# A change to a kernel

A Trainium2 kernel in raw Bass. Each change is traced through the code before it is run; then its result is given, and at the end why.

## The inputs

From the reference program:

~~~python
D_MODEL = 1024
BATCH = 1
SEQ = 256
DEPTH = 1
GRID_W = 64
CTX_LEN = 256
HEAD_DIM = 64
A_HEADS = 8
A_KV_HEADS = 2
A_GROUP = A_HEADS // A_KV_HEADS
A_WIDTH = A_HEADS * HEAD_DIM
B_HEADS = 4
B_V_DIM = 2 * HEAD_DIM
B_WIDTH = B_HEADS * B_V_DIM
N_BRANCH = 2
A_Q_COLS = A_HEADS * HEAD_DIM
A_KV_COLS = A_KV_HEADS * HEAD_DIM
B_QK_COLS = B_HEADS * 2 * HEAD_DIM
IN_SPLIT = [A_Q_COLS, A_KV_COLS, A_KV_COLS, B_QK_COLS, B_QK_COLS, B_WIDTH, D_MODEL, D_MODEL]
IN_COLS = sum(IN_SPLIT)
IN_OFFSETS = [int(v) for v in np.cumsum(IN_SPLIT)[:-1]]
ROPE_THETA = 10000.0
AXIS_PAIRS = HEAD_DIM // 4
Q_BLOCK = 128
N_EXPERTS = 32
TOP_K = 4
D_EXPERT = D_MODEL
SWIGLU_LIMIT = 7.0
SWIGLU_ALPHA = 1.702
MOE_BLOCK = 128
N_MOD = 6
EPS = 1e-6
SUBLN_EPS = 1e-5
DEPTH_2 = 2
N_MIXERS = 4
F32 = jnp.float32
OUT_SCALE = 0.5
A_HEADS_2 = 4
A_DQK = 128
A_DV = 256
A_CHUNK = 64
A_IN = 2 * A_HEADS_2 * A_DQK + 2 * A_HEADS_2 * A_DV + 2 * A_HEADS_2
B_HEADS_2 = 8
B_DH = 128
B_BLOCK = 256
def setup_inputs(seed=0):
    out = dict(first_inputs(seed))
    for name, value in second_inputs(seed + 1).items():
        if name != "x":
            out[name + "_2"] = value
    return out
def setup_inputs(seed=0):
    import zlib
    import numpy as np
    out = dict(_drawn_inputs(seed))
    spreads = {}
    factors = {'norm_attn': 4.703,
     'q_norm_a': 8.0,
     'k_norm_a': 8.0,
     'q_norm_b': 7.121,
     'k_norm_b': 7.069,
     'lambda_q1': 4.512,
     'lambda_q2': 8.0,
     'lambda_k2': 4.711,
     'subln_b': 4.081,
     'router_b': 4.101,
     'b_gate': 8.0,
     'b_up': 8.0,
     'b_down': 8.0,
     'norm_mix_2': 4.642,
     'norm_ffn_2': 5.021,
     'a_g_out_2': 8.0,
     'b_g_q_2': 8.0,
     'b_g_k_2': 8.0}
    for name, (base, spread) in spreads.items():
        noise = np.random.default_rng([zlib.crc32(name.encode()), seed]).standard_normal(out[name].shape)
        drawn = base * np.exp(spread * noise) if base else spread * noise
        out[name] = jnp.asarray(drawn.astype(out[name].dtype))
    for name, factor in factors.items():
        out[name] = (out[name] * factor).astype(out[name].dtype)
    return out
~~~

## The kernel

This version passes the check below. Parts that the changes do not touch are left out, as marked.

~~~python
from contextlib import ExitStack
import math
import numpy as np
import concourse.bass as bass
import concourse.mybir as mybir
F32 = mybir.dt.float32
I32 = mybir.dt.int32
ALU = mybir.AluOpType
ACT = mybir.ActivationFunctionType
AX = mybir.AxisListType.X
T = 256
D = 1024
KT = 8
NE = 32
EPS = 1e-6
NEG = -1e30
LAM_INIT = 0.8 - 0.6 * math.exp(0.0)
DFF = 2816
FK = DFF // 128
SLOT = 4096
NSLOT = 6
CAP = 64
LIMIT = CAP
ARENA = 21248
PCOL = {}
_at = 0
for _name, _n in (("norm_attn", 8), ("qna", 1), ("kna", 1), ("qnb", 1), ("knb", 1), ("subln", 1),
                  ("norm_mlp", 8), ("c2", 16), ("b_ada", 96), ("b_gate", 256), ("b_up", 256),
                  ("norm_mix", 16), ("norm_ffn", 16), ("a_g_out", 8), ("gq", 1), ("gk", 1),
                  ("lam", 4), ("bi", 1), ("bf", 1)):
    PCOL[_name] = _at
    _at += _n
NP = _at
CCOL = {}
_at = 0
for _name, _n in (("ident", 128), ("ones", 128), ("blk", 128), ("r1", 128), ("r2", 128), ("swp", 128),
                  ("cos1", 256), ("sin1", 256), ("mask0", 256), ("mask1", 256), ("inv", 1), ("iota", 128)):
    CCOL[_name] = _at
    _at += _n
NCC = _at
def shape_constants():
    c = np.zeros((128, NCC), np.float32)
    def put(name, a):
        c[:, CCOL[name]:CCOL[name] + a.shape[1]] = a
    i = np.arange(128)
    put("ident", np.eye(128, dtype=np.float32))
    put("ones", np.ones((128, 128), np.float32))
    put("blk", (i[:, None] // 64 == i[None, :] // 64).astype(np.float32))
    r = np.zeros((128, 128), np.float32)
    r[i[1::2], i[0::2]] = -1.0
    r[i[0::2], i[1::2]] = 1.0
    put("r1", r)
    r = np.zeros((128, 128), np.float32)
    r[i[16:32], i[0:16]] = -1.0
    r[i[0:16], i[16:32]] = 1.0
    put("r2", r)
    put("swp", ((i[:, None] + 64) % 128 == i[None, :]).astype(np.float32))
    n = np.arange(T)
    inv = (1.0 / (np.float32(10000.0) ** (np.arange(16, dtype=np.float32) / np.float32(16)))).astype(np.float32)
    ang = np.concatenate([(n // 64).astype(np.float32)[:, None] * inv,
                          (n % 64).astype(np.float32)[:, None] * inv], axis=1)
    pair = (i % 64) // 2
    put("cos1", np.cos(ang.astype(np.float64)).astype(np.float32).T[pair])
    put("sin1", np.sin(ang.astype(np.float64)).astype(np.float32).T[pair])
    for q in range(2):
        put(f"mask{q}", np.where(n[None, :] <= i[:, None] + 128 * q, 0.0, NEG).astype(np.float32))
    iv = np.zeros(128, np.float32)
    half = (np.float32(500000.0) ** (-np.arange(16, dtype=np.float32) * np.float32(2.0 / 32))).astype(np.float32)
    iv[0:16] = half
    iv[16:32] = half
    put("inv", iv[:, None])
    put("iota", np.tile(np.arange(128, dtype=np.float32) % CAP, (128, 1)))
    return c
class Queue:
    def __init__(self, sem):
        self.sem, self.n, self.items, self.met = sem, 0, [], {}
    def _waits(self, needs):
        top = {}
        def walk(x):
            if x is None:
                return
            if isinstance(x, list):
                for y in x:
                    walk(y)
                return
            k = id(x[0])
            if x[1] > self.met.get(k, 0) and x[1] > top.get(k, (None, 0))[1]:
                top[k] = x
# ... lines 89 to 93 left out
    def __call__(self, fn, *needs):
        self.n += 1
        self.items.append((self._waits(needs), fn, self.sem, 1))
        return (self.sem, self.n)
    def dma(self, fn, sem, count, *needs):
        self.items.append((self._waits(needs), fn, sem, 16))
        return (sem, count)
    def last(self):
        return (self.sem, self.n)
    def wait(self, *needs):
        self.items.append((self._waits(needs), None, None, 0))
    def replay(self, eng):
        self.play(eng, self.items)
# ... lines 107 to 121 left out
class Ring:
    def __init__(self, aps):
        self.aps, self.free = aps, [(k, []) for k in range(len(aps))]
    def take(self):
        assert self.free, "no buffer of the ring is free"
        k, readers = self.free.pop(0)
        return k, self.aps[k], readers
    def give(self, k, *readers):
        self.free.append((k, list(readers)))
def pipeline(gens, width):
    gens, active = list(gens), []
    while gens or active:
        if gens and len(active) < width:
            active.append(gens.pop(0))
        still = []
        for g in active:
            try:
                next(g)
                still.append(g)
            except StopIteration:
                pass
        active = still
def build(nc, A, stage=99):
    with ExitStack() as ctx:
        def sb(name, shape, dt=F32):
            return ctx.enter_context(nc.sbuf_tensor(name, shape, dt))
        def sem(name):
            return ctx.enter_context(nc.semaphore(name))
# ... lines 150 to 161 left out
        PS = [ctx.enter_context(nc.psum_tensor(f"ps{i}", [128, 512], F32)) for i in range(8)]
# ... lines 163 to 166 left out
        def C(name, w=128, p=128):
            return con[0:p, CCOL[name]:CCOL[name] + w]
        def P(name, j=0, w=1, p=128):
            return par[0:p, PCOL[name] + j:PCOL[name] + j + w]
        nld = [0]
        def load(dst, src):
            nld[0] += 16
            act.dma(lambda e: e.dma_start(dst, src), s_ld, nld[0])
        at = [0]
        def alloc(cols, p=128):
            a = arena[0:p, at[0]:at[0] + cols]
            at[0] += cols
            assert at[0] <= ARENA, at[0]
            return a
        def alloc3(k, n, p=128):
            return alloc(k * n, p).rearrange("p (k n) -> p k n", k=k)
        smat = [0]
        def tiny(cols, p=128):
            a = small[0:p, smat[0]:smat[0] + cols]
            smat[0] += cols
            assert smat[0] <= 640, smat[0]
            return a
        def phase():
            ends = [pe.last(), dve.last(), act.last(), pool.last()]
            for q in (pe, dve, act, pool):
                q.wait(ends)
            at[0] = 0
            smat[0] = 0
# ... lines 195 to 204 left out
        ld = (s_ld, nld[0])
        slot_n = [0] * NSLOT
        slots = Ring([ringt[:, i, :] for i in range(NSLOT)])
        class Slot:
            def __init__(self, key, src, k, n):
                self.key = key
                self.k, ap, free = slots.take()
                self.ap = ap[:, 0:k * n].rearrange("p (k n) -> p k n", k=k)
                slot_n[self.k] += 16
                dst = self.ap
                self.tok = sp.dma(lambda e: e.dma_start(dst, src), s_slot[self.k], slot_n[self.k], free)
            def done(self, *toks):
                slots.give(self.k, *toks)
        early = []
        def wcols(w, c0, n=512, k0=0, k=8, ahead=False):
            key = (w.tensor.name, w.offset, c0, n, k0, k)
            if early and not ahead:
                assert early[0].key == key, (early[0].key, key)
                return early.pop(0)
            slot = Slot(key, w.rearrange("(k p) n -> p k n", p=128)[:, k0:k0 + k, c0:c0 + n], k, n)
            if ahead:
                early.append(slot)
            return slot
        queues = [pe, dve, act, pool, sp]
        def fork(flag, t_flag, limit, within, beyond, extra):
# ... lines 230 to 254 left out
            return end
        bank = Ring([p[:, :] for p in PS])
        def mms(out, pairs, *needs):
            pairs = list(pairs)
            def go(e):
                for i, (l, r) in enumerate(pairs):
                    m = e.matmul(out, l, r, start=i == 0, stop=i == len(pairs) - 1, skip_group_check=True)
                return m
            return pe(go, *needs)
        def tt(q, out, a, b, op, *needs):
            return q(lambda e: e.tensor_tensor(out, a, b, op), *needs)
        def ts(q, out, a, s1, s2, op0, op1, *needs):
            if op1 is None:
                return q(lambda e: e.tensor_scalar(out, a, s1, None, op0), *needs)
            return q(lambda e: e.tensor_scalar(out, a, s1, s2, op0, op1), *needs)
        def stt(out, a, s, b, op0, op1, *needs, acc=None):
            if acc is None:
                return dve(lambda e: e.scalar_tensor_tensor(out, a, s, b, op0, op1), *needs)
            return dve(lambda e: e.scalar_tensor_tensor(out, a, s, b, op0, op1, accum_out=acc), *needs)
        def af(out, a, func, *needs, **kw):
            return act(lambda e: e.activation(out, a, func, **kw), *needs)
        def inv_rms(out, ss_ps, ss_tok, n, eps, free):
            a = ts(dve, out, ss_ps, 1.0 / n, eps, ALU.mult, ALU.add, ss_tok, free)
            b = af(out, out, ACT.Sqrt, a)
            c = dve(lambda e: e.reciprocal(out, out), b)
            return c, a
        def norm_full(src, src_tok, rs, sqb, free):
            s = af(sqb[:, :, :], src, ACT.Square, src_tok, free)
            b, ps, fr = bank.take()
            m = mms(ps[:, 0:T], [(C("ones"), sqb[:, k, :]) for k in range(KT)], s, ld, fr)
            t, used = inv_rms(rs, ps[:, 0:T], m, D, EPS, free)
            bank.give(b, used)
            return t
        hx = alloc3(KT, T)
        hc = ctxT
        sq = alloc3(KT, T)
        mod = sb("mod", [128, 96])
        sc2 = tiny(16)
        t_silu = af(sc2, P("c2", 0, 16), ACT.Silu, ld)
        c2 = sc2.rearrange("p (k t) -> p k t", t=2)
        mod_tok = []
        def ada():
            for s in range(12):
                w = wcols(A["w_ada"][0], 512 * s)
                b, ps, fr = bank.take()
                for j in range(4):
                    m = mms(ps[:, 2 * j:2 * j + 2], [(w.ap[:, k, 128 * j:128 * j + 128], c2[:, k, :]) for k in range(KT)],
                            w.tok, t_silu, fr)
                w.done(m)
                t = tt(dve, mod[:, 8 * s:8 * s + 8], ps[:, 0:8], P("b_ada", 8 * s, 8), ALU.add, m, ld)
                bank.give(b, t)
                mod_tok.append(t)
        ada()
        def M(part, k, who=0):
            j = 2 * (8 * part + k) + who
            return mod[:, j:j + 1]
        ga1 = tiny(16)
        gm1 = tiny(8)
        m3 = mod[:, :].rearrange("p (c k t) -> p c k t", c=6, t=2)
        for who in range(2):
            g = ga1.rearrange("p (t k) -> p t k", t=2)[:, who, :]
            t_g = stt(g, m3[:, 1, :, who], 1.0, P("norm_attn", 0, 8), ALU.add, ALU.mult, mod_tok[-1], ld)
        def modulated(src, dst, rs, t_rs, gcol, shcol, t_g, scr):
            for k in range(KT):
                n, buf, fr = scr.take()
                a = stt(buf[:, 0:T], src[:, k, :], gcol(k), rs, ALU.mult, ALU.mult, t_rs, t_g, fr)
                b = af(dst[:, k, :], buf[:, 0:T], ACT.Identity, a, bias=shcol(k))
                scr.give(n, b)
            return b
        scrA = [alloc(512) for _ in range(6)]
        scr = Ring(scrA)
        rsx = alloc(T)
        rsc = alloc(T)
        t_rsx = norm_full(xT[:, :, :], ld, rsx, sq, None)
        t_rsc = norm_full(ctxT[:, :, :], ld, rsc, sq, pe.last())
        t_hx = modulated(xT, hx, rsx, t_rsx, lambda k: ga1[:, k:k + 1], lambda k: M(0, k, 0), t_g, scr)
        t_hc = modulated(ctxT, hc, rsc, t_rsc, lambda k: ga1[:, 8 + k:9 + k], lambda k: M(0, k, 1), t_g, scr)
        lam = tiny(1)
        nlam = tiny(1)
        lamt = tiny(4)
        b, ps, fr = bank.take()
        t = tt(dve, lamt[0:64, 0:2], P("lam", 0, 2, 64), P("lam", 2, 2, 64), ALU.mult, ld)
        t = mms(ps[:, 0:2], [(C("ones")[0:64, :], lamt[0:64, 0:2])], t, ld, fr)
        t = af(lamt[:, 2:4], ps[:, 0:2], ACT.Exp, t)
        bank.give(b, t)
        t = tt(dve, lam, lamt[:, 3:4], lamt[:, 2:3], ALU.subtract, t)
        t_lam = ts(dve, nlam, lam, -LAM_INIT, None, ALU.add, None, t)
        def head_norm(ps, tok, b, n, gcol, blk, div, dst, rot=None, needs=None):
            ks, s, fs = scr.take()
            kq, q, fq = scr.take()
            t1 = af(s[:, 0:n], ps[:, 0:n], ACT.Square, tok, fs)
            b2, ps2, fr2 = bank.take()
            m = mms(ps2[:, 0:n], [(blk, s[:, 0:n])], t1, fr2)
            yield
            t2, used = inv_rms(s[:, n:2 * n] if n <= 256 else s[:, 0:n], ps2[:, 0:n], m, div, EPS, None)
            rs = s[:, n:2 * n] if n <= 256 else s[:, 0:n]
            bank.give(b2, used)
            if rot is None:
                t3 = stt(dst, ps[:, 0:n], gcol, rs, ALU.mult, ALU.mult, t2, needs)
                bank.give(b, t3)
                scr.give(ks, t3)
                scr.give(kq)
                yield t3
                return
            R, cs, sn, t_rot = rot
            t3 = stt(q[:, 0:n], ps[:, 0:n], gcol, rs, ALU.mult, ALU.mult, t2, fq)
            bank.give(b, t3)
            yield
# ... lines 363 to 379 left out
        T_ = {}
        def run(gen, key):
            for t in gen:
                if t is not None:
                    T_[key] = t
                yield
        def qk_chunk(w, col, rhs, t_rhs, gcol, dst, rot, key, last=False):
            b, ps, fr = bank.take()
            m = mms(ps[:, 0:T], [(w.ap[:, k, col:col + 128], rhs[:, k, :]) for k in range(KT)], w.tok, t_rhs, fr)
            if last:
                w.done(m)
            yield
            yield from run(head_norm(ps, m, b, T, gcol, C("blk"), 64, dst, rot), key)
        W_in = A["w_in"][0]
        w0 = wcols(W_in, 0)
        w1 = wcols(W_in, 512)
        def v_tok(w, c0, n, rhs_tiles, dst, key, done=None):
            for j, (h, tk, q) in enumerate(rhs_tiles):
                b, ps, fr = bank.take()
                m = mms(ps[:, 0:n], [(h[:, k, 128 * q:128 * q + 128], w.ap[:, k, c0:c0 + n]) for k in range(KT)], w.tok, tk, fr)
                T_[key, j] = af(dst(j), ps[:, 0:n], ACT.Copy, m)
                bank.give(b, T_[key, j])
            return m
        four = [(hx, t_hx, 0), (hx, t_hx, 1), (hc, t_hc, 0), (hc, t_hc, 1)]
        pipeline([qk_chunk(w0, 128 * c, hx, t_hx, P("qna"), qa[:, c, :], rot1, ("qa", c), c == 3) for c in range(4)], 2)
        pipeline([qk_chunk(w1, 0, hx, t_hx, P("kna"), kA[:, 0:T], rot1, ("ka", 0)),
                  qk_chunk(w1, 0, hc, t_hc, P("kna"), kA[:, T:2 * T], None, ("ka", 1)),
                  qk_chunk(w1, 256, hx, t_hx, P("qnb"), qb[:, 0, :], rot1, ("qb", 0)),
                  qk_chunk(w1, 384, hx, t_hx, P("qnb"), qb[:, 1, :], rot1, ("qb", 1))], 2)
        m = v_tok(w1, 128, 128, four, lambda j: va[:, j, :], "va")
        w1.done(m)
        b, ps, fr = bank.take()
        m = mms(ps, [(C("swp"), kA)], T_["ka", 0], T_["ka", 1], fr)
        T_["kS"] = af(kS, ps, ACT.Copy, m)
        bank.give(b, T_["kS"])
        w2 = wcols(W_in, 1024)
        w3 = wcols(W_in, 1536)
        w4 = wcols(W_in, 2048)
        gens = [qk_chunk(w2, 0, hx, t_hx, P("qnb"), qb[:, 2, :], rot1, ("qb", 2)),
                qk_chunk(w2, 128, hx, t_hx, P("qnb"), qb[:, 3, :], rot1, ("qb", 3))]
        for c in range(4):
            w, col = (w2, 256 + 128 * c) if c < 2 else (w3, 128 * (c - 2))
            gens.append(qk_chunk(w, col, hx, t_hx, P("knb"), kb[:, c, 0:T], rot1, ("kb", c, 0)))
            gens.append(qk_chunk(w, col, hc, t_hc, P("knb"), kb[:, c, T:2 * T], None, ("kb", c, 1), c == 1))
        pipeline(gens, 2)
        m = v_tok(w3, 256, 256, four, lambda j: vb[:, j, 0:256], "vb0")
        w3.done(m)
        m = v_tok(w4, 0, 256, four, lambda j: vb[:, j, 256:512], "vb1")
        m_w4 = m
        yaT = alloc3(4, T)
        ybT = alloc3(4, T)
        PT = Ring([alloc3(4, T), sq[:, 0:4, :]])
        smcol = sb("smcol", [128, 256])
        smn = [0]
        def smc():
            smn[0] = (smn[0] + 1) % 64
            return smcol[:, 4 * smn[0]:4 * smn[0] + 4]
        def softmax(qap, kap, n, scale, tq, mask=None):
            b, ps, fr = bank.take()
            m = mms(ps[:, 0:n], [(qap, kap)], tq, fr)
            yield
            st = smc()
            src = ps[:, 0:n]
            kp, p, fp = scr.take()
            if mask is not None:
                m = tt(dve, p[:, 0:n], ps[:, 0:n], mask, ALU.add, m, fp)
                bank.give(b, m)
                src = p[:, 0:n]
            t = dve(lambda e: e.tensor_reduce(st[:, 0:1], src, AX, ALU.max), m)
            t = ts(dve, st[:, 1:2], st[:, 0:1], -scale, None, ALU.mult, None, t)
            t = af(p[:, 0:n], src, ACT.Exp, t, fp, bias=st[:, 1:2], scale=scale, accum_out=st[:, 2:3])
            if mask is None:
                bank.give(b, t)
            yield
            t = dve(lambda e: e.reciprocal(st[:, 3:4], st[:, 2:3]), t)
            yield (kp, p, st, t)
        def turn(p, tp, n, pt, qt, ftok):
            b, ps, fr = bank.take()
            def go(e):
                for j in range(n // 128):
                    mm = e.transpose(ps[:, 128 * j:128 * j + 128], p[:, 128 * j:128 * j + 128], C("ident"))
                return mm
            m = pe(go, tp, fr, ld)
            src = ps[:, 0:n].rearrange("p (j q) -> p j q", q=128)
            t = af(pt[:, 0:n // 128, 128 * qt:128 * qt + 128], src, ACT.Copy, m, ftok)
            bank.give(b, t)
            return m, t
        def last_of(gen):
            r = None
            for r in gen:
                if r is None:
                    yield
            return r
        def head_a(h):
            g, half = h // 4, 64 * (h % 2)
            K, tk = (kA, [T_["ka", 0], T_["ka", 1]]) if g == h % 2 else (kS, T_["kS"])
            kpt, pt, fpt = PT.take()
            ev = []
            for qt in range(2):
                kp, p, st, t = yield from last_of(softmax(
                    qa[half:half + 64, h // 2, 128 * qt:128 * qt + 128], K[half:half + 64, :], 512, 0.125,
                    [tk, T_["qa", h // 2]]))
                t = ts(dve, p, p, st[:, 3:4], None, ALU.mult, None, t)
                yield
                m, e = turn(p, t, 512, pt, qt, fpt)
                scr.give(kp, m)
                ev.append(e)
            yield
            b, ps, fr = bank.take()
            m = mms(ps[half:half + 64, 0:T], [(va[:, j, 64 * g:64 * g + 64], pt[:, j, :]) for j in range(4)],
                    ev, [T_["va", j] for j in range(4)], fr)
            PT.give(kpt, m)
            T_["ya", h] = af(yaT[half:half + 64, h // 2, :], ps[half:half + 64, 0:T], ACT.Copy, m)
            bank.give(b, T_["ya", h])
            yield
        pipeline([head_a(h) for h in range(8)], 2)
        def head_b(h):
            kpt, pt, fpt = PT.take()
            ev = []
            for qt in range(2):
                r = []
                for mm in range(2):
                    half = 64 * mm
                    r.append((yield from last_of(softmax(
                        qb[half:half + 64, h, 128 * qt:128 * qt + 128], kb[half:half + 64, h, :], 512, 0.125,
                        [T_["qb", h], T_["kb", h, 0], T_["kb", h, 1]]))))
                (k0, p0, s0, t0), (k1, p1, s1, t1) = r
                t = tt(dve, s1[:, 3:4], s1[:, 3:4], nlam, ALU.mult, t1, t_lam)
                t = ts(dve, p1, p1, s1[:, 3:4], None, ALU.mult, None, t)
                t = stt(p0, p0, s0[:, 3:4], p1, ALU.mult, ALU.add, t, t0)
                scr.give(k1, t)
                yield
                m, e = turn(p0, t, 512, pt, qt, fpt)
                scr.give(k0, m)
                ev.append(e)
            yield
            b, ps, fr = bank.take()
            m = mms(ps[:, 0:T], [(vb[:, j, 128 * h:128 * h + 128], pt[:, j, :]) for j in range(4)],
                    ev, [T_["vb0", j] for j in range(4)], [T_["vb1", j] for j in range(4)], fr)
            PT.give(kpt, m)
            ks, s, fs = scr.take()
            t = af(s[:, 0:T], ps[:, 0:T], ACT.Square, m, fs)
            b2, ps2, fr2 = bank.take()
            m = mms(ps2[:, 0:T], [(C("ones"), s[:, 0:T])], t, fr2)
            yield
            t, used = inv_rms(s[:, T:2 * T], ps2[:, 0:T], m, 128, 1e-5, None)
            bank.give(b2, used)
            t = stt(s[:, 0:T], ps[:, 0:T], P("subln"), s[:, T:2 * T], ALU.mult, ALU.mult, t)
            bank.give(b, t)
            T_["yb", h] = ts(dve, ybT[:, h, :], s[:, 0:T], 1.0 - LAM_INIT, None, ALU.mult, None, t)
            scr.give(ks, T_["yb", h])
            yield
        pipeline([head_b(h) for h in range(4)], 2)
        att = [pe.last(), dve.last(), act.last()]
        sga = ctxT
        sgb = kb.rearrange("p k n -> p (k n)").rearrange("p (k n) -> p k n", k=8)
        w5 = wcols(W_in, 2560)
        w6 = wcols(W_in, 3072)
        w7 = wcols(W_in, 3584)
        w8 = wcols(W_in, 4096, 256)
        gcols = [(w4, 256), (w4, 384)] + [(w, 128 * j) for w in (w5, w6, w7) for j in range(4)] + [(w8, 0), (w8, 128)]
        for i, (w, col) in enumerate(gcols):
            b, ps, fr = bank.take()
            m = mms(ps[:, 0:T], [(w.ap[:, k, col:col + 128], hx[:, k, :]) for k in range(KT)], w.tok, fr, m_w4)
            if i in (1, 5, 9, 13, 15):
                w.done(m)
            dst = (sga if i < 8 else sgb)[:, i % 8, :]
            t = af(dst, ps[:, 0:T], ACT.Sigmoid, m, att)
            bank.give(b, t)
            T_["g", i] = t
        mg = sq
        for half in range(2):
            wa = wcols(A["w_oa"][0], 512 * half, 512, 0, 4)
            wb = wcols(A["w_ob"][0], 512 * half, 512, 0, 4)
            for j in range(4):
                c = 4 * half + j
                b, ps, fr = bank.take()
                m1 = mms(ps[:, 0:T], [(wa.ap[:, k, 128 * j:128 * j + 128], yaT[:, k, :]) for k in range(4)],
                         wa.tok, [T_["ya", h] for h in range(8)], fr)
                m2 = mms(ps[:, T:2 * T], [(wb.ap[:, k, 128 * j:128 * j + 128], ybT[:, k, :]) for k in range(4)],
                         wb.tok, [T_["yb", h] for h in range(4)])
                t1 = tt(dve, mg[:, c, :], ps[:, 0:T], sga[:, c, :], ALU.mult, m2, T_["g", c])
                kt_, u, fu = scr.take()
                t2 = tt(dve, u[:, 0:T], ps[:, T:2 * T], sgb[:, c, :], ALU.mult, m2, T_["g", 8 + c], fu)
                bank.give(b, t2)
                t3 = tt(dve, mg[:, c, :], mg[:, c, :], u[:, 0:T], ALU.add, t1, t2)
                scr.give(kt_, t3)
            wa.done(m1)
            wb.done(m2)
        def project_out(w_, K, src, t_src, gate, split=8):
            for half in range(2):
                ws = [wcols(w_, 512 * half, 512, k0, min(8, K - k0)) for k0 in range(0, K, 8)]
                for j in range(4):
                    c = 4 * half + j
                    b, ps, fr = bank.take()
                    prs = [(ws[k // 8].ap[:, k % 8, 128 * j:128 * j + 128], src[:, k, :]) for k in range(K)]
                    m = mms(ps[:, 0:T], prs, [w.tok for w in ws], t_src, fr)
                    if gate is None:
                        t = tt(dve, xT[:, c, :], ps[:, 0:T], xT[:, c, :], ALU.add, m)
                    else:
                        t = stt(xT[:, c, :], ps[:, 0:T], gate(c), xT[:, c, :], ALU.mult, ALU.add, m)
                    bank.give(b, t)
                for w in ws:
                    w.done(m)
            return t
        t_x = project_out(A["w_out"][0], KT, mg, t3, lambda c: M(2, c))
        def moe(t_x, following):
            phase()
            h2 = alloc3(KT, T)
            sq = alloc3(KT, T)
            scr = Ring([alloc(512) for _ in range(4)])
            rs = alloc(T)
            wT = alloc(T, NE)
            gm1 = tiny(8)
            t_g = stt(gm1, m3[:, 4, :, 0], 1.0, P("norm_mlp", 0, 8), ALU.add, ALU.mult)
            t_rs = norm_full(xT[:, :, :], t_x, rs, sq, None)
            t_h = modulated(xT, h2, rs, t_rs, lambda k: gm1[:, k:k + 1], lambda k: M(3, k), t_g, scr)
            tw, tm, Gs = [], [], []
            mT = alloc(T, NE)
            for q in range(2):
                b, ps, fr = bank.take()
                m = mms(ps[:, 0:NE], [(h2[:, k, 128 * q:128 * q + 128], rw[:, k, :]) for k in range(KT)], t_h, fr)
                L, E_, G, Q, R_ = (tiny(NE) for _ in range(5))
                m8, s = tiny(8), tiny(4)
                t = tt(dve, L, ps[:, 0:NE], rb[:, :], ALU.add, m)
                bank.give(b, t)
                t = dve(lambda e, m8=m8, L=L: e.max(m8, L), t)
                t0 = ts(dve, s[:, 0:1], m8[:, 0:1], -1.0, None, ALU.mult, None, t)
                te = af(E_, L, ACT.Exp, t0, bias=s[:, 0:1])
                t1 = dve(lambda e, G=G, L=L, m8=m8, s=s: e.tensor_scalar(
                    G, L, m8[:, 3:4], 0.0, ALU.is_gt, ALU.add, accum_out=s[:, 1:2]), t)
                t2 = ts(dve, Q, L, m8[:, 3:4], None, ALU.is_equal, None, t)
                t3 = dve(lambda e, R_=R_, Q=Q: e.tensor_tensor_scan(R_, Q, Q, 0.0, ALU.add, ALU.bypass), t2)
                t4 = ts(dve, R_, R_, s[:, 1:2], 4.0, ALU.add, ALU.is_le, t3, t1)
                t5 = tt(dve, Q, Q, R_, ALU.mult, t4)
                t6 = tt(dve, G, G, Q, ALU.add, t5)
                Wt = E_
                t7 = stt(Wt, G, 1.0, E_, ALU.mult, ALU.mult, t6, te, acc=s[:, 2:3])
# ... lines 618 to 654 left out
            Y = [PS[4 + c // 2][:, T * (c % 2):T * (c % 2) + T] for c in range(8)]
# ... lines 656 to 661 left out
            for q in range(2):
                for g in range(2):
                    b, ps, fr = bank.take()
                    def go(e, ps=ps, q=q, g=g):
                        for j in range(4):
                            m = e.transpose(ps[:, 128 * j:128 * j + 128],
                                            h2[:, 4 * g + j, 128 * q:128 * q + 128], C("ident"))
                        return m
                    m = pe(go, t_h, fr)
                    t_tok = af(htok[:, q, 512 * g:512 * g + 512], ps, ACT.Copy, m)
                    bank.give(b, t_tok)
            mark = at[0]
            def finish(m):
                for c in range(8):
                    stt(xT[:, c, :], Y[c], M(5, c), xT[:, c, :], ALU.mult, ALU.add, m)
                for args in following:
                    wcols(*args, ahead=True)
            def swiglu(out, ps, gsl, usl, ex, f, m, s, fs, scale_by, free):
                n = gsl.stop - gsl.start
                g, u = s[:, 0:n], s[:, T:T + n]
                t1 = ts(dve, g, ps[:, gsl], P("b_gate", 8 * ex + f), 7.0, ALU.add, ALU.min, m, fs)
                t2 = ts(dve, u, ps[:, usl], P("b_up", 8 * ex + f), 7.0, ALU.add, ALU.min, m, fs)
                t3 = af(out, g, ACT.Sigmoid, t1, free, scale=1.702)
                t4 = ts(dve, u, u, -7.0, 1.0, ALU.max, ALU.add, t2)
                if scale_by is not None:
                    t4 = tt(dve, u, u, scale_by[0], ALU.mult, t4, scale_by[1])
                t5 = tt(dve, g, g, u, ALU.mult, t4, t3)
                return tt(dve, out, out, g, ALU.mult, t5), t2
            def routed():
                at[0] = mark
                xgs = Ring([alloc3(KT, CAP) for _ in range(2)])
                aTs = Ring([alloc3(KT, CAP) for _ in range(2)])
                ygs = Ring([alloc(512) for _ in range(2)])
                PwTs = Ring([alloc(T) for _ in range(2)])
                Ss = Ring([alloc(6 * CAP) for _ in range(2)])
                guss = Ring([alloc3(3, D, CAP) for _ in range(2)])
                def gather(ex):
                    kS_, S, fS = Ss.take()
                    kx, xg, fx = xgs.take()
                    kp, PwT, fp = PwTs.take()
                    for q in range(2):
                        t1 = ts(dve, S[:, CAP * q:CAP * q + CAP], C("iota", CAP), posK[:, q, ex:ex + 1], None,
                                ALU.is_equal, None, t_pos, fS)
                    for q in range(2):
                        t2 = ts(dve, S[:, 2 * CAP * (q + 1):2 * CAP * (q + 2)], C("iota"), posK[:, q, ex:ex + 1],
                                Gs[q][0][:, ex:ex + 1], ALU.is_equal, ALU.mult, t_pos, fS)
                    b, ps, fr = bank.take()
                    def go(e):
                        for j in range(KT):
                            for q in range(2):
                                m = e.matmul(ps[:, CAP * j:CAP * j + CAP], htok[:, q, 128 * j:128 * j + 128],
                                             S[:, CAP * q:CAP * q + CAP], start=q == 0, stop=q == 1,
                                             skip_group_check=True)
                        return m
                    m = pe(go, t1, t_tok, fr)
                    t = af(xg[:, :, :], ps.rearrange("p (j s) -> p j s", j=KT), ACT.Copy, m, fx)
                    bank.give(b, t)
                    b2, ps2, fr2 = bank.take()
                    def go2(e):
                        for q in range(2):
                            m = e.transpose(ps2[:, 128 * q:128 * q + 128], S[:, 2 * CAP * (q + 1):2 * CAP * (q + 2)],
                                            C("ident"))
                        return m
                    m = pe(go2, t2, fr2)
                    tp = af(PwT, ps2[:, 0:T], ACT.Copy, m, fp)
                    bank.give(b2, tp)
                    Ss.give(kS_, m)
                    return kx, xg, t, kp, PwT, tp
                def gate_up(ex, xg, t_xg):
                    two = [bank.take() for _ in range(2)]
                    sel = C("ident")[:, ex:ex + 1].to_broadcast([128, CAP])
                    def bias(e):
                        for h in range(2):
                            for r in range(2):
                                m = e.matmul(two[h][1][CAP * r:CAP * r + CAP, :], sel, brow[:, r, 512 * h:512 * h + 512],
                                             start=True, stop=False, skip_group_check=True)
                        return m
                    pe(bias, t_br, [x[2] for x in two])
                    for kh in range(2):
                        w = [wcols(W[ex], 0, 1024, 4 * kh, 4) for W in (Wg, Wu)]
                        def go(e, w=w, kh=kh):
                            for k in range(4):
                                for h in range(2):
                                    for r in range(2):
                                        m = e.matmul(two[h][1][CAP * r:CAP * r + CAP, :], xg[:, 4 * kh + k, :],
                                                     w[r].ap[:, k, 512 * h:512 * h + 512], start=False,
                                                     stop=kh == 1 and k == 3, skip_group_check=True)
                            return m
                        m = pe(go, [x.tok for x in w], t_xg)
                        for x in w:
                            x.done(m)
                    return two, m
                def act_of(two, m):
                    kg, gus, fg = guss.take()
                    out = []
                    for h in range(2):
                        sl = slice(512 * h, 512 * h + 512)
                        g, u, sg = gus[:, 0, sl], gus[:, 1, sl], gus[:, 2, sl]
                        ps = two[h][1]
                        t1 = ts(dve, g, ps[0:CAP, :], 7.0, None, ALU.min, None, m, fg)
                        t2 = ts(dve, u, ps[CAP:2 * CAP, :], 7.0, -7.0, ALU.min, ALU.max, m, fg)
                        bank.give(two[h][0], t1, t2)
                        t3 = af(sg, g, ACT.Sigmoid, t1, fg, scale=1.702)
                        t4 = stt(u, u, 1.0, g, ALU.add, ALU.mult, t2, t1)
                        out.append(tt(dve, u, u, sg, ALU.mult, t4, t3))
                    return kg, gus, out
                def down(ex, kg, gus, t_act):
                    kaT, aT, fa = aTs.take()
                    b, ps, fr = bank.take()
                    def turn_act(e, h):
                        for j in range(4 * h, 4 * h + 4):
                            m = e.transpose(ps[:, CAP * j:CAP * j + CAP], gus[:, 1, 128 * j:128 * j + 128],
                                            C("ident", CAP, CAP))
                        return m
                    m0 = pe(lambda e: turn_act(e, 0), t_act[0], fr)
                    m1 = pe(lambda e: turn_act(e, 1), t_act[1])
                    guss.give(kg, m1)
                    t = af(aT[:, :, :], ps.rearrange("p (j s) -> p j s", j=KT), ACT.Copy, m1, fa)
                    bank.give(b, t)
                    b, ps2, fr = bank.take()
                    for kh in range(2):
                        wd = wcols(Wd[ex], 0, 1024, 4 * kh, 4)
                        def go(e, wd=wd, kh=kh):
                            for k in range(4):
                                for h in range(2):
                                    m = e.matmul(ps2[CAP * h:CAP * h + CAP, :], aT[:, 4 * kh + k, :],
                                                 wd.ap[:, k, 512 * h:512 * h + 512], start=kh == 0 and k == 0,
                                                 stop=kh == 1 and k == 3, skip_group_check=True)
                            return m
                        m = pe(go, wd.tok, t, fr)
                        wd.done(m)
                    aTs.give(kaT, m)
                    ky, yg, fy = ygs.take()
                    t = af(yg, ps2, ACT.Copy, m, fy)
                    bank.give(b, t)
                    return ky, yg, t
                def put_back(ex, ky, yg, t_yg, kp, PwT, t_pw):
                    def go(e):
                        for c in range(4):
                            for h in range(2):
                                m = e.matmul(Y[4 * h + c], yg[CAP * h:CAP * h + CAP, 128 * c:128 * c + 128],
                                             PwT[CAP * h:CAP * h + CAP, :], start=False, stop=ex == NE - 1,
                                             skip_group_check=True)
                        return m
                    m = pe(go, t_yg, t_pw)
                    ygs.give(ky, m)
                    PwTs.give(kp, m)
                    return m
                nxt = gather(0)
                owed = None
                for ex in range(NE):
                    kx, xg, t_xg, kp, PwT, t_pw = nxt
                    two, m = gate_up(ex, xg, t_xg)
                    xgs.give(kx, m)
                    kg, gus, t_act = act_of(two, m)
                    if owed is not None:
                        put_back(*owed)
                    if ex + 1 < NE:
                        nxt = gather(ex + 1)
                    ky, yg, t_yg = down(ex, kg, gus, t_act)
                    owed = (ex, ky, yg, t_yg, kp, PwT, t_pw)
                finish(put_back(*owed))
            def dense():
                at[0] = mark
                acts = Ring([alloc3(KT, T)])
                wb = Ring([alloc(T), alloc(T)])
                for ex in range(NE):
                    ka, ac, fa = acts.take()
                    b, bt, fb = bank.take()
                    m = mms(bt[:, 0:T], [(C("ident")[0:NE, ex:ex + 1].to_broadcast([NE, 128]), wT)], tw, fb)
                    kw, wbt, fw = wb.take()
                    t_wb = af(wbt, bt[:, 0:T], ACT.Copy, m, fw)
                    bank.give(b, t_wb)
                    toks = []
                    w = [wcols(W[ex], 0, 1024, k0, 4) for W, k0 in order[0:4]]
                    for f in range(8):
                        b, ps, fr = bank.take()
                        for r in range(2):
                            m = mms(ps[:, T * r:T * r + T], [(w[2 * (k // 4) + r].ap[:, k % 4, 128 * f:128 * f + 128],
                                                              h2[:, k, :]) for k in range(KT)], [x.tok for x in w], fr)
                        ks, s, fs = scr.take()
                        t, used = swiglu(ac[:, f, :], ps, slice(0, T), slice(T, 2 * T), ex, f, m, s, fs, (wbt, t_wb), fa)
                        bank.give(b, used)
                        scr.give(ks, t)
                        toks.append(t)
                    for x in w:
                        x.done(m)
                    wb.give(kw, t)
                    for kh in range(2):
                        wd = wcols(Wd[ex], 0, 1024, 4 * kh, 4)
                        def go(e, wd=wd, kh=kh, ac=ac, last=ex == NE - 1):
                            for k in range(4):
                                for c in range(8):
                                    m = e.matmul(Y[c], wd.ap[:, k, 128 * c:128 * c + 128], ac[:, 4 * kh + k, :],
                                                 start=False, stop=last and kh == 1 and k == 3, skip_group_check=True)
                            return m
# ... lines 858 to 862 left out
        if stage >= 2:
            Wa = A["a_w_in"][0]
            t_x = moe(t_x, [(Wa, 512 * i) for i in range(6)] if stage >= 3 else [])
        def normed(t_x, gname, layer):
            u = alloc3(KT, T)
            sq = alloc3(KT, T)
            rs = alloc(T)
            t_rs = norm_full(xT[:, :, :], t_x, rs, sq, None)
            for k in range(KT):
                t = stt(u[:, k, :], xT[:, k, :], P(gname, 8 * layer + k), rs, ALU.mult, ALU.mult, t_rs)
            return u, t, sq
        def ffn(t_x, layer):
# ... lines 875 to 877 left out
            W = A["ffn_w_in"][layer]
# ... lines 879 to 893 left out
        def mlstm(t_x):
# ... lines 895 to 904 left out
            W = A["a_w_in"][0]
# ... lines 906 to 1013 left out
        def moba(t_x):
# ... lines 1015 to 1023 left out
            PT = Ring([alloc3(2, T), alloc3(2, T)])
# ... lines 1025 to 1027 left out
            MAGIC = 12582912.0
# ... lines 1029 to 1042 left out
            W = A["b_w_in"][0]
            def chunk(w, col, gcol, dst, key, last):
                b, ps, fr = bank.take()
                m = mms(ps[:, 0:T], [(w.ap[:, k, col:col + 128], u[:, k, :]) for k in range(KT)], w.tok, t_u, fr)
                if last:
                    w.done(m)
                yield
                yield from run(head_norm(ps, m, b, T, gcol, C("ones"), 128, dst, rot2), key)
# ... lines 1051 to 1103 left out
STAGE = 99
_DIRECT = ["b_down", "b_gate", "b_up", "router_w", "router_b", "w_ada", "w_in", "w_oa", "w_ob", "w_out", "w_gate", "w_up", "w_down"]
_SECOND = {"a_w_in": "a_w_in_2", "a_w_out": "a_w_out_2", "b_w_in": "b_w_in_2", "b_w_out": "b_w_out_2",
           "ffn_w_in": "ffn_w_in_2", "ffn_w_out": "ffn_w_out_2", "positions": "positions_2"}
def kernel(**inputs):
# ... lines 1109 to 1112 left out
    I = {k: _np.asarray(v) for k, v in inputs.items()}
    par = _np.zeros((128, NP), _np.float32)
    def put(name, a):
        par[0:a.shape[0], PCOL[name]:PCOL[name] + a.shape[1]] = a
    def cols(v):
        return _np.ascontiguousarray(v.reshape(-1, 128).T)
    def twice(v):
        return _np.concatenate([v, v])[:, None]
# ... lines 1121 to 1146 left out
    A = {n: nc.dram_tensor(f"in_{n}", a.shape, _mybir.dt.from_np(a.dtype), kind="ExternalInput").ap()
         for n, a in arrays.items()}
    A["out"] = nc.dram_tensor("out_0", (D, T), F32, kind="ExternalOutput").ap()
# ... lines 1150 to 1153 left out
~~~

## The check

Each version is built for the chip and then run in the instruction-level simulator with its race detector on. The run must end, and the outputs must be finite and agree with the reference within bounds. A version can fail by a data race, a semaphore race, a deadlock, NaN or inf, wrong values, a read of memory that it has not written, or a refusal by the build. The simulator fills memory that was never written with NaN and refuses most reads of bytes that still belong to an earlier tile.

## Change 1, to the kernel above

~~~diff
--- before.py
+++ after.py
@@ -34,7 +34,7 @@
 CCOL = {}
 _at = 0
 for _name, _n in (("ident", 128), ("ones", 128), ("blk", 128), ("r1", 128), ("r2", 128), ("swp", 128),
-                  ("cos1", 256), ("sin1", 256), ("mask0", 256), ("mask1", 256), ("inv", 1), ("iota", 128)):
+                  ("cos1", 256), ("sin1", 256), ("mask0", 256), ("mask1", 256), ("inv", 1), ("iota", 128), ("sel2", 2)):
     CCOL[_name] = _at
     _at += _n
 NCC = _at
@@ -69,6 +69,7 @@
     iv[0:16] = half
     iv[16:32] = half
     put("inv", iv[:, None])
+    put("sel2", (i[:, None] % 32 == np.arange(2)[None, :]).astype(np.float32))
     put("iota", np.tile(np.arange(128, dtype=np.float32) % CAP, (128, 1)))
     return c
 class Queue:
@@ -289,22 +290,40 @@
         hc = ctxT
         sq = alloc3(KT, T)
         mod = sb("mod", [128, 96])
-        sc2 = tiny(16)
-        t_silu = af(sc2, P("c2", 0, 16), ACT.Silu, ld)
-        c2 = sc2.rearrange("p (k t) -> p k t", t=2)
+        c32 = alloc3(KT, 32)
+        t_c0 = pool(lambda e: e.memset(c32, 0.0))
+        t_silu = af(c32[:, :, 0:2], P("c2", 0, 16).rearrange("p (k t) -> p k t", t=2), ACT.Silu, ld, t_c0)
         mod_tok = []
-        def ada():
-            for s in range(12):
-                w = wcols(A["w_ada"][0], 512 * s)
-                b, ps, fr = bank.take()
+        scr = Ring([alloc(512) for _ in range(6)])
+        def ada(s):
+            w = wcols(A["w_ada"][0], 512 * s)
+            b, ps, fr = bank.take()
+            def go(e):
+                for r in range(2):
+                    for g in range(4):
+                        m = e.matmul(ps[32 * g:32 * g + 32, :], c32[:, g + 4 * r, :], w.ap[:, g + 4 * r, :],
+                                     start=r == 0, stop=r == 1, skip_group_check=True)
+                return m
+            m = pe(go, w.tok, t_silu, fr)
+            w.done(m)
+            yield
+            kr, rows, fr = scr.take()
+            t = af(rows, ps, ACT.Copy, m, fr)
+            bank.give(b, t)
+            yield
+            b, ps2, fr = bank.take()
+            def go2(e):
                 for j in range(4):
-                    m = mms(ps[:, 2 * j:2 * j + 2], [(w.ap[:, k, 128 * j:128 * j + 128], c2[:, k, :]) for k in range(KT)],
-                            w.tok, t_silu, fr)
-                w.done(m)
-                t = tt(dve, mod[:, 8 * s:8 * s + 8], ps[:, 0:8], P("b_ada", 8 * s, 8), ALU.add, m, ld)
-                bank.give(b, t)
-                mod_tok.append(t)
-        ada()
+                    m = e.matmul(ps2[:, 2 * j:2 * j + 2], rows[:, 128 * j:128 * j + 128], C("sel2", 2),
+                                 start=True, stop=True, skip_group_check=True)
+                return m
+            m = pe(go2, t, fr)
+            scr.give(kr, m)
+            t = tt(dve, mod[:, 8 * s:8 * s + 8], ps2[:, 0:8], P("b_ada", 8 * s, 8), ALU.add, m, ld)
+            bank.give(b, t)
+            mod_tok.append(t)
+            yield
+        pipeline([ada(s) for s in range(4)], 3)
         def M(part, k, who=0):
             j = 2 * (8 * part + k) + who
             return mod[:, j:j + 1]
@@ -321,8 +340,6 @@
                 b = af(dst[:, k, :], buf[:, 0:T], ACT.Identity, a, bias=shcol(k))
                 scr.give(n, b)
             return b
-        scrA = [alloc(512) for _ in range(6)]
-        scr = Ring(scrA)
         rsx = alloc(T)
         rsc = alloc(T)
         t_rsx = norm_full(xT[:, :, :], ld, rsx, sq, None)
@@ -428,7 +445,7 @@
         m_w4 = m
         yaT = alloc3(4, T)
         ybT = alloc3(4, T)
-        PT = Ring([alloc3(4, T), sq[:, 0:4, :]])
+        PT = Ring([alloc3(4, T), sq[:, 0:4, :], sq[:, 4:8, :]])
         smcol = sb("smcol", [128, 256])
         smn = [0]
         def smc():
@@ -492,7 +509,7 @@
             T_["ya", h] = af(yaT[half:half + 64, h // 2, :], ps[half:half + 64, 0:T], ACT.Copy, m)
             bank.give(b, T_["ya", h])
             yield
-        pipeline([head_a(h) for h in range(8)], 2)
+        pipeline([g for h in range(8) for g in ([head_a(h)] + ([ada(4 + h // 2)] if h % 2 == 0 else []))], 3)
         def head_b(h):
             kpt, pt, fpt = PT.take()
             ev = []
@@ -529,7 +546,7 @@
             T_["yb", h] = ts(dve, ybT[:, h, :], s[:, 0:T], 1.0 - LAM_INIT, None, ALU.mult, None, t)
             scr.give(ks, T_["yb", h])
             yield
-        pipeline([head_b(h) for h in range(4)], 2)
+        pipeline([g for h in range(4) for g in (head_b(h), ada(8 + h))], 3)
         att = [pe.last(), dve.last(), act.last()]
         sga = ctxT
         sgb = kb.rearrange("p k n -> p (k n)").rearrange("p (k n) -> p k n", k=8)
@@ -582,7 +599,7 @@
                 for w in ws:
                     w.done(m)
             return t
-        t_x = project_out(A["w_out"][0], KT, mg, t3, lambda c: M(2, c))
+        t_x = project_out(A["w_out"][0], KT, mg, [t3] + mod_tok, lambda c: M(2, c))
         def moe(t_x, following):
             phase()
             h2 = alloc3(KT, T)
@@ -695,16 +712,18 @@
                 PwTs = Ring([alloc(T) for _ in range(2)])
                 Ss = Ring([alloc(6 * CAP) for _ in range(2)])
                 guss = Ring([alloc3(3, D, CAP) for _ in range(2)])
-                def gather(ex):
+                def select(ex):
                     kS_, S, fS = Ss.take()
-                    kx, xg, fx = xgs.take()
-                    kp, PwT, fp = PwTs.take()
                     for q in range(2):
                         t1 = ts(dve, S[:, CAP * q:CAP * q + CAP], C("iota", CAP), posK[:, q, ex:ex + 1], None,
                                 ALU.is_equal, None, t_pos, fS)
                     for q in range(2):
                         t2 = ts(dve, S[:, 2 * CAP * (q + 1):2 * CAP * (q + 2)], C("iota"), posK[:, q, ex:ex + 1],
                                 Gs[q][0][:, ex:ex + 1], ALU.is_equal, ALU.mult, t_pos, fS)
+                    return kS_, S, t1, t2
+                def gather(kS_, S, t1, t2):
+                    kx, xg, fx = xgs.take()
+                    kp, PwT, fp = PwTs.take()
                     b, ps, fr = bank.take()
                     def go(e):
                         for j in range(KT):
@@ -807,17 +826,19 @@
                     ygs.give(ky, m)
                     PwTs.give(kp, m)
                     return m
-                nxt = gather(0)
+                nxt = gather(*select(0))
                 owed = None
                 for ex in range(NE):
                     kx, xg, t_xg, kp, PwT, t_pw = nxt
+                    if ex + 1 < NE:
+                        sel = select(ex + 1)
                     two, m = gate_up(ex, xg, t_xg)
                     xgs.give(kx, m)
                     kg, gus, t_act = act_of(two, m)
                     if owed is not None:
                         put_back(*owed)
                     if ex + 1 < NE:
-                        nxt = gather(ex + 1)
+                        nxt = gather(*sel)
                     ky, yg, t_yg = down(ex, kg, gus, t_act)
                     owed = (ex, ky, yg, t_yg, kp, PwT, t_pw)
                 finish(put_back(*owed))
~~~

### Trace

1. The hunks in order.
 - `CCOL` gains `"sel2"` (2 columns), so `NCC` goes from 1921 to 1923.
 - `shape_constants` fills `sel2`.
 - The `ada` hunk replaces `sc2`/`c2` by `c32` (256 arena columns, zeroed on pool). It moves `scr` up and makes `ada(s)` a generator with 32-partition matmul outputs, a row copy and a fold through `sel2`. Only s = 0..3 run there.
 - `scrA` goes away.
 - `PT` gains `sq[:, 4:8, :]`.
 - The head_a and head_b pipelines get `ada(4..11)` and width 3.
 - `project_out` waits on all of `mod_tok`.
 - `gather` is split into `select` and `gather`, and `select(ex+1)` is issued before `gate_up(ex)`.

2. Constants. `put("sel2", (i[:, None] % 32 == np.arange(2)[None, :])...)` gives [128, 2], with ones at partitions 32g+t in column t. The growth is 8 bytes per partition. The arena gains 256 columns in this phase. The visible allocations are hx 2048, sq 2048, scr 3072, rsx+rsc 512, yaT, ybT and PT 3072, plus ctxT 2048 and the q/k/v buffers, whose lines are left out. By their use the q/k/v buffers take about 7680 columns (qa 1024, kA and kS 1024, qb 1024, kb 2048, va 512, vb 2048). That makes about 20480 + 256 against 21248, so it fits.

3. `c32` initialisation. `t_c0 = pool(... e.memset(c32, 0.0))` covers all 8×32 columns. The Silu writes `c32[:, :, 0:2]` after `t_c0`, from a [128, 8, 2] view of `P("c2", 0, 16)`, whose columns are 2k+t. PE waits `t_silu`, which follows both the memset and `ld`. The padding columns 2..31 read by PE are therefore written and ordered through ACT. GpSimd touches SBUF only.

4. The arithmetic of `go`. For r=0, g=0..3, `ps[32g:32g+32, :]` receives c32[:, g].T @ w[:, g] with start set. For r=1, k = g+4 is added with stop. Does a start in quadrant 1 erase quadrant 0's partial sum? The Trainium skill's PSUM page says that `first_mm` clears the bank only over the quadrants written and that groups in different quadrants are independent. Each group fills exactly one quadrant. The output starts are 0, 32, 64 and 96 with 32 columns, which are legal column tiles. All matmuls use K=128, so there is one row tile and no row-tile collision. N=512 fp32 is one bank.

5. The fold. `af(rows, ps, ACT.Copy, m, fr)` copies all 128×512 elements, each written by step 4. In `go2`, ps2[:, 2j+t] = sum over g of rows[32g+t, 128j+p], which is the full sum over k = 0..7. The rows with t ≥ 2 are zero times weight and are masked as well. `mod[:, 8*s:8*s + 8]` keeps the layout j-major, t-minor, as before. Does PE read `sel2` before the load? `go` of the same generator waited `t_silu`, after ACT's wait on `ld`, and `go2` follows it on PE.

6. Late binding. Functions are kept in `items` and called at replay. In `ada`, `go` closes over `w`, `ps`; `go2` over `rows`, `ps2`. Each name is assigned once per generator frame, and the reassigned `fr`, `t` and `m` are passed as needs at once (inside `go`, `m` is local). In `routed`, the new `sel` does not disturb `gate_up`, which assigns its own local `sel`.

7. Who reads `mod` early? s=0,1 is part 0 and s=2,3 is part 1. `t_g` waits `mod_tok[-1]`, the token of s=3, since the generators start in order and run equal steps. The DVE queue is strict FIFO by the skill, and s=2's add is an earlier count. `M(0, k)` is the bias on ACT after `a`, a DVE op behind `t_g`. Part 2 is s=4,5: every matmul of `project_out` waits `[t3] + mod_tok`, with 12 entries by then, and the DVE gate read follows that matmul. Parts 3..5 are read after `phase()`, whose waits include `dve.last()`.

8. Weight slots. During head_a, w0 to w3 are done and w4 is held until the gate loop. `ada` takes a slot and calls `w.done(m)` in the same step, so at most 2 of 6 are out. The DMA waits that slot's readers and its own semaphore; PE waits `w.tok`. `early` is still empty, so no key assertion arises. Every wait names a token created earlier in build order, so no cycle can form.

9. Ring capacity under width 3. In the head_a list h0, a4, h1, h2, a5, h3, ..., once a4 ends h0, h1 and h2 can be active together. PT has 3 entries, each returned before its head's last yield, and each head has one scr buffer. In the head_b list b0, a8, b1, a9, b2, ..., after a8 and a9 end b0, b1 and b2 may coexist. Each holds at most p0 and p1, which is 6 of 6. `s` is taken only after both are given. Two heads plus one ada make 5. Banks: a head_b tail holds b and b2 across one yield, so three heads hold at most 6 of 8; an ada holds one across a yield. No `assert self.free` trips. `smc` has 64 entries for 32 softmaxes.

10. The new PT entry. Does the first write to `sq[:, 4:8, :]` race with norm_full's PE reads, given empty readers? The writer in `turn` waits `m`, a PE transpose issued after those matmuls, and PE matmuls complete in program order per the skill. Later `mg = sq` is written by DVE after `m2`, a PE group issued after every head's PV matmul, and those waited the ACT writers `ev`. The order holds.

11. Shared scr buffers. head_norm's non-rotated path does `scr.give(kq)` without readers. Can ada's `rows` then overwrite something still being read? The lost readers were issued before that take. The same head_norm then goes through Square on ACT, `mms` on PE, DVE and Sqrt on ACT, so ACT and DVE have waited past those readers before any later use. Part of head_norm is left out, but this chain is printed. ada returns its buffer with `scr.give(kr, m)`, and the next writers wait: `fp` in softmax, `fs` in head_b, `fr` in modulated.

12. PSUM reuse in ada. Bank b goes back with the ACT copy token, and ps2's bank with the DVE add token; the next PE user takes `fr` as a need. No read meets a write.

13. `select`/`gather`. One Ss buffer is outstanding at a time out of two. select(1) takes slot 1; gather(1) returns it with the last transpose token; select(2) takes slot 0 and waits gather(0)'s transposes, which sit behind the S reads of `go`. The last trip, ex=31, skips both. `t1` and `t2` still gate `go` and `go2`. xgs and PwTs are taken at the same place as before.

14. Removed names. `scrA`, `sc2` and `c2` have no other printed reader. Left-out parts of head_norm, mlstm and moba are not judged.

15. Weighing. The riskiest accesses are the four-quadrant accumulation in one bank, closed by the per-quadrant clear with matching `start=r == 0`, and the full use of scr by three head_b, closed by 6 of 6. Nothing printed produces a fault, so the forecast is a pass, with some doubt left for unseen lines.

Verdict before the run: it passes the check (chance of passing: 87 in 100).

### Result

The version passed the check.

## Why change 1 passed

A near version read memory that it had not written, or went out of bounds:

~~~text
RuntimeError: Attempt to read data for psum tensor ps0 (id: 1) accessed memory that's uninitialized
~~~

From that version to this one:

~~~diff
--- before.py
+++ after.py
@@ -312,13 +312,13 @@
             bank.give(b, t)
             yield
-            b, ps, fr = bank.take()
+            b, ps2, fr = bank.take()
             def go2(e):
                 for j in range(4):
-                    m = e.matmul(ps[:, 2 * j:2 * j + 2], rows[:, 128 * j:128 * j + 128], C("sel2", 2),
+                    m = e.matmul(ps2[:, 2 * j:2 * j + 2], rows[:, 128 * j:128 * j + 128], C("sel2", 2),
                                  start=True, stop=True, skip_group_check=True)
                 return m
             m = pe(go2, t, fr)
             scr.give(kr, m)
-            t = tt(dve, mod[:, 8 * s:8 * s + 8], ps[:, 0:8], P("b_ada", 8 * s, 8), ALU.add, m, ld)
+            t = tt(dve, mod[:, 8 * s:8 * s + 8], ps2[:, 0:8], P("b_ada", 8 * s, 8), ALU.add, m, ld)
             bank.give(b, t)
             mod_tok.append(t)
~~~

The place that could most easily have broken is the pair of deferred closures in `ada(s)`. `go` and `go2` are stored in `Queue.items` and called only at replay, after the generator has finished, so each reads the last value of any name it closes over. In this version `go` writes `ps` and `go2` writes `ps2`, from `b, ps2, fr = bank.take()`; each name is bound once per generator, so `go` still sees the bank that `af(rows, ps, ACT.Copy, m, fr)` was given when it was issued.

The near version wrote `b, ps, fr = bank.take()` a second time. At replay `go` then put its four quadrant groups into the second bank, while the row copy, whose `ps` was passed as a value, read the first bank. Nothing had written that bank, and the message says so: "psum tensor ps0 (id: 1) accessed memory that's uninitialized". The message does not name the reading instruction; it is likely the first `ada`'s copy, since `ps0` is the ring's first bank.

The deciding rule comes from the code: Python closures bind names late, and the queue replays later. The quadrant accumulation is also sound: the PSUM page limits the `first_mm` clear to the quadrants written.

On a chip. No chip run of this version is shown, and a pass in the simulator leaves that open.

The trace in hindsight. The forecast was right. Step 6 decided it: "Each name is assigned once per generator frame" holds for `w`, `ps`, `rows` and `ps2`, and the near version breaks exactly that for `ps`. Step 4 closes the other real risk by the per-quadrant clear.

Step 13 holds on recount: "select(2) takes slot 0 and waits gather(0)'s transposes, which sit behind the S reads of `go`" is right, and so is "One Ss buffer is outstanding at a time out of two". One clause of step 8 is wrong: `Slot` passes only `free` as the needs of `sp.dma`, so the weight DMA increments its slot's semaphore and does not wait on it; the verdict does not rest on that clause.

Step 2's figure of 7680 columns for q/k/v buffers is inferred from use, as their allocations are left out; the build's acceptance settles the fit. Steps 11 and 14 leaned on partly omitted lines. The run showed no race in the `scr` sharing of step 11.

To carry over. When a queue stores closures for later replay, check that no name a closure captures is bound again in its frame after the closure is made, especially where a generator takes a second bank from the same ring.
